# A change to a kernel

A Trainium2 kernel in raw Bass. Each change is traced through the code before it is run; then its result is given, and at the end why.

## The inputs

From the reference program:

~~~python
D_MODEL = 2048
BATCH = 1
SEQ = 256
DEPTH = 1
D_MIX = D_MODEL
D_POOL = D_MIX // 2
POOL_WINDOWS = (2, 4, 8, 16)
N_POOL_GROUPS = len(POOL_WINDOWS)
POOL_GROUP = D_POOL // N_POOL_GROUPS
D_ATTN = D_MIX - D_POOL
HEAD_DIM = 128
N_HEADS = D_ATTN // HEAD_DIM
IDX_HEADS = 16
IDX_DIM = 64
TOPK_MAX = 256
Q_BLOCK = 128
D_FF = 5632
CONV_WIDTH = 3
EPS = 1e-6
D_IN = D_POOL + 3 * D_ATTN + IDX_HEADS * IDX_DIM + IDX_DIM + IDX_HEADS
DEPTH_2 = 2
N_MIXERS = 2
N_FOX_LAYERS = (DEPTH_2 + 1) // 2
N_RET_LAYERS = DEPTH_2 // 2
FOX_HEAD_DIM = 128
FOX_HEADS = D_MODEL // FOX_HEAD_DIM
FOX_WIDTH = FOX_HEADS * FOX_HEAD_DIM
FOX_BLOCK = 128
FOX_IN_COLS = 4 * FOX_WIDTH + FOX_HEADS
RET_QK_DIM = 256
RET_HEADS = D_MODEL // RET_QK_DIM
RET_V_DIM = 2 * RET_QK_DIM
RET_QK_WIDTH = RET_HEADS * RET_QK_DIM
RET_V_WIDTH = RET_HEADS * RET_V_DIM
RET_CHUNK = 128
RET_IN_COLS = 2 * RET_QK_WIDTH + 2 * RET_V_WIDTH
ROPE_BASE = 10000.0
LN_EPS = 1e-5
GN_EPS = 1e-6
QK_EPS = 1e-6
def setup_inputs(seed=0):
    out = dict(first_inputs(seed))
    for name, value in second_inputs(seed + 1).items():
        if name != "x":
            out[name + "_2"] = value
    return out
def setup_inputs(seed=0):
    import zlib
    import numpy as np
    out = dict(_drawn_inputs(seed))
    spreads = {}
    factors = {'pool_scale': 4.675,
     'q_norm_g': 8.0,
     'k_norm_g': 8.0,
     'ffn_norm_g': 4.061,
     'conv_b': 8.0,
     'fox_b_f_2': 3.858,
     'fox_q_gain_2': 8.0,
     'fox_k_gain_2': 8.0}
    for name, (base, spread) in spreads.items():
        noise = np.random.default_rng([zlib.crc32(name.encode()), seed]).standard_normal(out[name].shape)
        drawn = base * np.exp(spread * noise) if base else spread * noise
        out[name] = jnp.asarray(drawn.astype(out[name].dtype))
    for name, factor in factors.items():
        out[name] = (out[name] * factor).astype(out[name].dtype)
    return out
~~~

## The kernel

This version passes the check below. Parts that the changes do not touch are left out, as marked.

~~~python
import numpy as np
import concourse.bass as bass
from concourse import mybir
from contextlib import ExitStack
F32 = mybir.dt.float32
F32R = mybir.dt.float32r
ALU = mybir.AluOpType
ACT = mybir.ActivationFunctionType
AX = mybir.AxisListType.X
P = 128
S = 256
TOK = S // P
D = 2048
# ... lines 14 to 18 left out
HD = 128
# ... lines 20 to 41 left out
FOX_HEADS = 16
GROUP = 4
# ... lines 44 to 46 left out
RET_GROUPS = RET_HEADS // RET_PAIR
# ... lines 48 to 51 left out
STRIDE, TAIL_STRIDE = 5, 2
TAIL = 3 * TAIL_STRIDE + 6
# ... lines 54 to 59 stand in the diff
L1_BLOCKS = 2 + 1 + 2 + 3 + 8 + 3 + 4 + 8
FFN_IN, FFN_OUT = 2 * CH, NOUT * 2
# ... lines 62 to 69 left out
RET_B = FOX_B + 1 + FOX_GROUPS * 9 + 4
# ... lines 71 to 73 left out
class Count:
    def __init__(self, base, per=0, i=None):
        if isinstance(i, int):
            base, per, i = base + per * i, 0, None
        self.base, self.per, self.i = base, per, i
    def at(self, k=0, times=1):
        v = (self.base + k) * times
        return v if self.i is None else self.i * (self.per * times) + v
    def plus(self, k):
        return Count(self.base + k, self.per, self.i)
    def over(self, n):
        return Count(self.base // n, self.per // n, self.i)
    def some(self):
        return self.i is not None or self.base > 0
def constants():
    pen = np.zeros((P, 3 * P), np.float32)
# ... lines 90 to 110 left out
def mixers_kernel(nc, x, x_cols, w_in_narrow, fox_w_forget, w_in, pool_w, w_out, w_up, w_down, fox_w_in, fox_b_f, fox_w_out,
# ... lines 112 to 114 left out
    with ctx:
        def sb(name, shape, dt=F32):
            return ctx.enter_context(nc.sbuf_tensor(name, shape, dt))
        def sem(name):
            return ctx.enter_context(nc.semaphore(name))
# ... lines 120 to 130 left out
        qk = sb("qk", [P, TOK, 8, HD])
        tmp = sb("tmp", [P, 4 * COL])
        qT = sb("qT", [P, 2, S])
        kT = sb("kT", [P, 2, S])
# ... lines 135 to 140 left out
        pen = sb("pen", [P, 3 * P])
        top8 = sb("top8", [P, 2, 8])
        w_idx = sb("w_idx", [P, TOK, IDX_HEADS])
        ident = sb("ident_sb", [P, P])
# ... lines 145 to 148 left out
        gains = sb("gains", [P, 80])
# ... lines 150 to 168 left out
        spare = z[:, 4:6, :, :].rearrange("p b t c -> p (b t c)")
# ... lines 170 to 181 left out
        def part(at, *shape):
# ... lines 183 to 189 left out
        th = part(4112, 4, S)
        gbc = part(0, 2, D)
        att_gain, xT = arena[:, 0:KT], part(KT, KT, S)
        decay_rows = arena[:, 0:FOX_HEADS * S]
# ... lines 194 to 199 stand in the diff
        v_lo = rounded("v_lo", arena_at, RET_PAIR, TOK, COL)
        s_hi, s_lo = (rounded(n, arena_at + D * 4 + k * 3 * P * 4, 3 * P) for k, n in enumerate(("s_hi", "s_lo")))
        acc_banks = ctx.enter_context(nc.psum_tensor("acc", [P, 4, COL], F32))
        mix_banks = ctx.enter_context(nc.psum_tensor("mix", [P, 4, COL], F32))
# ... lines 204 to 210 stand in the diff
        drained = [sem("drained0"), sem("drained1")]
# ... lines 212 to 238 left out
        want, got, added, pc = sem("power_want"), sem("power_got"), sem("power_added"), sem("power_const")
# ... lines 240 to 250 stand in the diff
                self.normal, self.y_sb = sem(p + "normal"), sem(p + "y_sb")
                self.y_mm, self.y_hi, self.y_lo = sem(p + "y_mm"), sem(p + "y_hi"), sem(p + "y_lo")
        att, fox = Att("att_"), Att("fox_")
# ... lines 254 to 260 stand in the diff
                                                         for n in ("copied", "turned", "up", "aff", "c1", "conv"))
# ... lines 262 to 380 left out
        def _(pool):
            def load(dst, src, s):
                pool.dma_start(dst, src).then_inc(s, 16)
# ... lines 384 to 429 left out
            pool.wait_ge(fox.biased, FOX_HEADS)
# ... lines 431 to 438 left out
            pool.wait_ge(r_o_mm, RET_HEADS)
# ... lines 440 to 450 left out
        def _(pe):
            def mm(o, l, r, start, stop):
                return nc.tensor.matmul(o, l, r, start=start, stop=stop)
# ... lines 454 to 577 left out
            def forget_block(g, blk):
# ... lines 579 to 583 left out
                for k in range(KT):
                    w = w_hi[:, g.base % SPLIT, k * FORGET_PAD:k * FORGET_PAD + n]
                    mm(o, w, x_hi[:, k, :], k == 0, False)
                    done = mm(o, w, x_lo[:, k, :], False, k == KT - 1)
                done.then_inc(used, 1)
# ... lines 589 to 594 stand in the diff
                    for a in range(2):
                        for t in range(TOK):
                            c = a * S + t * P
# ... lines 598 to 609 stand in the diff
                    if h > 0:
                        pe.wait_ge(A.p_sb, n.at())
                    for c in range(3):
                        done = nc.tensor.transpose(M[2][:, c * P:(c + 1) * P], p_sb[:, c * P:(c + 1) * P], ident[:])
                    done.then_inc(A.p_mm, 1)
                elif what == "V":
# ... lines 616 to 618 left out
                    if h > 0:
                        pe.wait_ge(*((A.y_sb, n.at()) if A is fox else (A.y_lo, n.at())))
                    v = z[:, 2, :, h * HD:(h + 1) * HD]
# ... lines 622 to 632 stand in the diff
                    if s < 8:
                        out_slot(g, blk, y0, 4, s)
# ... lines 635 to 641 left out
            def columns_block(g, free, banks, step, slot=0, phase=None, halved=False, first=FIRST_HALF):
                def part(c, order):
# ... lines 644 to 689 left out
                for c in range(CH):
# ... lines 691 to 698 left out
                    if halved and c == CH - 2:
                        part(c, halves[0])
                        pe.wait_ge(lo_done, g.at(c + 2))
                        part(c + 1, halves[0]).then_inc(half_done, 1)
# ... lines 703 to 714 left out
            def spread(s):
                if s == 13:
                    pe.wait_ge(v_full, 16)
                    pe.wait_ge(d_full, 1)
                    mm(acc[1][0][:, 0:S], ones[:], diag, True, True).then_inc(rbc_mm, 1)
# ... lines 720 to 775 left out
            def scales(s):
                if s == 4:
                    block_out(pe, Count(FFN_B))
                    pe.wait_ge(d_full, 2)
                    mm(acc[0][0][:, 0:S], ones[:], diag, True, True).then_inc(rbc_mm, 1)
# ... lines 781 to 804 left out
            def forget(s):
# ... lines 806 to 816 left out
            for b in range(1, 3):
                in_block(Count(FOX_0 + 1 + 8 * b), Count(FOX_B + 1 + b), forget, 8 * b)
            gate_block(Count(FOX_0 + 25), Count(FOX_B + 4), forget, 24)
            per = FOX_IN + FOX_OUT
            def fox_group(i):
# ... lines 822 to 828 stand in the diff
                pe.wait_ge(fox.y_lo, n.at(4))
                if i < FOX_GROUPS - 1:
                    out_blocks(g.plus(32), blk.plus(5), 0, 4, none, 0)
                    return
                step = att_slots(fox, Count(FOX_HEADS - 4), Count(FOX_GROUPS - 1), blk.plus(5), TAIL_STRIDE)
                att_tail(g.plus(32), blk.plus(5), 0, step, 4, (fox.y_lo, FOX_HEADS), 3)
# ... lines 835 to 865 stand in the diff
                        mm(M[bank][:], sh, vh, c < 2, False)
                        mm(M[bank][:], sh, vl, False, False)
                        done = mm(M[bank][:], sl, vh, False, c != 1)
                    done.then_inc(r_o_mm, 1)
                elif what == "Y":
                    pe.wait_ge(r_y, n.at(1))
                    for k in range(4):
                        for t in range(TOK):
# ... lines 874 to 880 stand in the diff
                        if s - stride * h in RET_AT:
                            ret_step(RET_AT[s - stride * h], n.plus(h), h, group, blk0)
                return step
# ... lines 884 to 892 left out
            def ret_group(i):
# ... lines 894 to 896 left out
                group = Count(-1, 1, i) if not last else Count(RET_GROUPS - 2)
# ... lines 898 to 941 left out
        def _(act):
            def a_(o, i_, f, **kw):
                return nc.scalar.activation(o, i_, f, **kw)
            def split(g, k):
# ... lines 946 to 954 left out
                a_(hi, raw[:, g.base % RAW, :], ACT.Copy).then_inc(hi_done, 1)
            def drain(g, blk, zb, free=(), rms=False, to=z):
                act.wait_ge(used, g.at())
                for s, v in free:
                    act.wait_ge(s, v)
                par = blk.base % 2
                for t in range(TOK):
                    done = a_(to[:, zb, t, :], acc[par][t][:], ACT.Copy, **({"scale": rs[:, t:t + 1]} if rms else {}))
                done.then_inc(drained[par], 1)
            def xt_out(phase, j):
                if phase == 3 and j == 0:
                    for k in range(2):
# ... lines 967 to 970 left out
                        a_(x_hi[:, k, :], M[3 * k][:, 0:S], ACT.Identity, scale=gains[:, G_LG + k:G_LG + k + 1],
                           bias=gains[:, G_LB + k:G_LB + k + 1]).then_inc(xt_hi if k else ln_first_hi, 1)
                    return
                if phase == 3:
# ... lines 975 to 977 left out
                    for k in range(2):
                        c = 2 * j + k
                        done = a_(tq[:, j % 2, k * S:(k + 1) * S], M[j % 4][:, k * S:(k + 1) * S], ACT.Identity,
                                  scale=gains[:, G_LG + c:G_LG + c + 1], bias=gains[:, G_LB + c:G_LB + c + 1])
# ... lines 982 to 995 left out
                for k in range(2):
                    c = 2 * j + k
                    src = M[j % 4][:, k * S:(k + 1) * S] if phase else xT[:, c, :]
                    done = a_(x_hi[:, c, :], src, ACT.Copy, scale=gain[:, c:c + 1])
                done.then_inc(xt_hi, 1)
            def squares(phase, t):
# ... lines 1002 to 1026 left out
            def slots(g, n, step, s0=0):
                for s in range(s0, s0 + n):
                    split(g, s - s0 + LEAD)
                    step(s)
            none = lambda s: None
            def att_step(A, what, n, h, gq, gk):
                if what == "E":
                    act.wait_ge(A.qk_mm, n.at(1))
                    if h > 0:
                        act.wait_ge(A.s_mm, n.at())
                    a_(qT[:, 0, :], M[0][:, 0:S], ACT.Copy, scale=gains[:, gq:gq + 1])
                    a_(kT[:, 0, :], M[0][:, S:2 * S], ACT.Copy, scale=gains[:, gk:gk + 1]).then_inc(A.qk_sb, 1)
                elif what == "P":
                    act.wait_ge(A.maxed, n.at(1))
                    if h > 0:
                        act.wait_ge(A.p_mm, n.at())
                    for t in range(TOK):
                        c = slice(t * P, (1 + 2 * t) * P)
                        done = a_(p_sb[:, c], s_sb[:, c], ACT.Exp, bias=nmax[:, t:t + 1], accum_out=sums[:, t:t + 1])
                    done.then_inc(A.exped, 1)
                elif what == "C":
                    act.wait_ge(A.p_mm, n.at(1))
# ... lines 1049 to 1063 stand in the diff
                    if s < 8:
                        split(g, s + LEAD)
# ... lines 1066 to 1076 left out
            act.dma_start(gains[:, 0:VECTORS], vectors).then_inc(g_full, 16)
            act.wait_ge(ones_set, 1)
            a_(sums[:], ones[:, 0:TOK], ACT.Copy)
            def by_halves(j):
                for k in range(KC):
# ... lines 1082 to 1087 left out
                    a_(w_hi[:, j, c], raw[:, j, c], ACT.Copy).then_inc(hi_done if k else first_hi, 1)
            def copy_low(out, banks, g, done):
                act.wait_ge(*g)
                a_(out, banks[:, :, S:2 * S], ACT.Copy).then_inc(done, 1)
            def spread(s):
# ... lines 1093 to 1097 left out
                if s == 15:
                    act.wait_ge(rbc_mm, 1)
                    a_(rbc, acc[1][0][:, 0:S], ACT.Copy).then_inc(rbc_sb, 1)
# ... lines 1101 to 1110 left out
            a_(kwT[0:NARROW, :], acc[0][0][0:NARROW, 0:S], ACT.Copy).then_inc(drained[0], 1)
# ... lines 1112 to 1131 left out
            drain(Count(42), Count(5), 0, rms=True)
            slots(Count(42), 8, pool_step, 8)
            drain(Count(50), Count(6), 1, rms=True)
            slots(Count(50), 8, pool_step, 16)
            drain(Count(58), Count(7), 2, [(pooled, 2)], rms=True)
# ... lines 1137 to 1141 left out
            drain(Count(82), Count(16), 0, [(att.normed, 1)], rms=True)
            slots(Count(82), 8, step, 8)
            drain(Count(90), Count(17), 1, rms=True)
            slots(Count(90), 8, step, 16)
            drain(Count(98), Count(18), 2, [(att.y_mm, 4)], rms=True)
# ... lines 1147 to 1150 left out
            def copy_out(g, pair, a, banks):
# ... lines 1152 to 1154 left out
                a_(up[a][:, :, 2:S + 2], banks[:, :, S:2 * S], ACT.Copy).then_inc(u_copied[a], 1)
            def up_drain(g, blk, pair, a):
                drain(g, blk, a, [(u_turned[a], pair.at(-1))] if pair.plus(-1).some() else [], rms=True)
# ... lines 1158 to 1177 left out
            def tanh(pair):
                act.wait_ge(u_conv[0], pair.at(0, 2) + 2)
                a_(flat(th), flat(conv[0]), ACT.Tanh, scale=0.5).then_inc(u_tanh, 1)
            def high(n, y0, f=0, nf=4):
                act.wait_ge(u_act, n.at(1))
                a_(flat(y_hi[:, y0 + f:y0 + f + nf, :]), flat(conv[1][:, f:f + nf, :]), ACT.Copy).then_inc(u_hi, 1)
            def gate_part(pair, g):
                def step(s):
                    if s == 0:
                        copy_out(g, pair, 0, mix_banks)
                    elif s in (1, 2):
                        affine(pair, 0, (2 * s - 2, 2 * s - 1))
                    elif s == 5:
                        tanh(pair)
                return step
            def gate_rows(pair):
                def step(s):
                    if s >= 1:
                        place(pair, 0, s - 1)
                return step
            def value_rows(pair):
                def step(s):
                    if s == 0:
                        place(pair, 0, 7)
                    else:
                        place(pair, 1, s - 1)
                    if 2 <= s < 6:
                        affine(pair, 0, (s - 2,))
                    elif s == 7:
                        tanh(pair)
                return step
            def rows_end(pair, y0):
                def step(s):
                    if s == 0:
                        place(pair, 1, 7)
                    elif s in (1, 2):
                        affine(pair, 1, (2 * s - 2, 2 * s - 1))
                    elif s == 6:
                        high(pair, y0)
# ... lines 1217 to 1239 left out
            def scales(s):
                if s == 0:
                    copy_out(Count(FFN_0 + 8), Count(0), 0, acc_banks)
                elif s == 4:
                    act.wait_ge(rbc_mm, 2)
                    a_(rbc, acc[0][0][:, 0:S], ACT.Copy).then_inc(rbc_sb, 1)
# ... lines 1246 to 1263 left out
            drain(g.plus(8), Count(FOX_B), 0)
            def forget(s):
# ... lines 1266 to 1269 left out
                if s == 9:
                    block_out(act, Count(FOX_B + 1))
                    a_(fT[:, 1, :], fT[:, 0, :], ACT.Abs).then_inc(f_step, 1)
                    act.wait_ge(f_step, 1)
                    a_(fT[:, 1, :], fT[:, 1, :], ACT.Exp, scale=-1.0).then_inc(f_step, 1)
                    act.wait_ge(f_step, 2)
                    a_(fT[:, 2, :], fT[:, 1, :], ACT.Ln, bias=1.0).then_inc(f_step, 1)
            def tanh_gate(gated, zb, t_sem, n, blk):
                block_out(act, blk)
                if n.some():
                    act.wait_ge(gated, n.at())
                a_(tmp[:, 0:TOK * COL], z[:, zb, :, :].rearrange("p t c -> p (t c)"), ACT.Tanh, scale=0.5)\
                    .then_inc(t_sem, 1)
            slots(g.plus(8), 1, none)
            def gate_low(g, blk, i, n):
                f = 2 * ((blk.base + n) % 2)
# ... lines 1286 to 1294 stand in the diff
            tanh_gate(fox.gated, 3, fox.tanh, Count(0), Count(FOX_B + 5))
            per = FOX_IN + FOX_OUT
# ... lines 1297 to 1310 stand in the diff
                gate_low(g.plus(32), blk.plus(3), i, 1)
                tanh_gate(fox.gated, 3, fox.tanh, Count(i), blk.plus(4))
            for i in range(1, FOX_GROUPS - 1):
                fox_group(i)
                slots(Count(FOX_0 + 1 + FOX_IN - per + 32, per, i), 8, none)
# ... lines 1316 to 1329 left out
            def ret_slots(n, y=y_hi, stride=RET_STRIDE):
                def step(s):
                    h, r = s // stride, s % stride
# ... lines 1333 to 1345 stand in the diff
                        for t in range(TOK):
                            done = a_(y_sb[:, t, :], tmp[:, (2 + t) * COL:(3 + t) * COL], ACT.Copy, scale=rstd[:, t:t + 1])
                        done.then_inc(r_y, 1)
                    elif r == 7:
                        act.wait_ge(r_y_mm, m.at(1))
                        for k in range(2):
                            done = a_(y[:, 4 * h + 2 * k:4 * h + 2 * k + 2, :].rearrange("p k s -> p (k s)"),
                                      M[2 + k][:], ACT.Copy, scale=0.5)
                        done.then_inc(r_hi, 1)
                return step
            g = Count(RET_0)
# ... lines 1357 to 1363 stand in the diff
                drain(g.plus(8 * b + 8), Count(RET_B + b), b)
                if b >= 4:
                    tanh_gate(r_gated, b, r_tanh, Count(b - 4), Count(RET_B + b))
            per = RET_IN + RET_OUT
# ... lines 1368 to 1374 stand in the diff
                    if b in (2, 3):
                        drain(g.plus(8 * b + 8), blk.plus(b), b - 2, free.get(b, ()), to=v_hi)
                        continue
                    drain(g.plus(8 * b + 8), blk.plus(b), b, free.get(b, ()))
# ... lines 1379 to 1389 left out
        def _(v):
            V = nc.vector
            def link(ins):
                dve_n[0] += 1
                ins.then_inc(dve, 1)
                v.wait_ge(dve, dve_n[0])
            class Chain:
                def __init__(self, s, n, per):
                    self.s, self.n, self.per, self.k = s, n, per, 0
                def link(self, ins):
                    self.k += 1
                    ins.then_inc(self.s, 1)
                    v.wait_ge(self.s, self.n.at(0, self.per) + self.k)
# ... lines 1403 to 1453 left out
            def xt_out(phase, j):
# ... lines 1455 to 1462 left out
                for k in range(2):
                    c = 2 * j + k
                    src = M[j % 4][:, k * S:(k + 1) * S] if phase else xT[:, c, :]
# ... lines 1466 to 1487 left out
            def slots(g, n, step=lambda s: None, s0=0):
                for s in range(s0, s0 + n):
                    split(g, s - s0 + LEAD)
                    step(s)
# ... lines 1492 to 1508 left out
            def norm_qk(A, link, part, zr, k):
                t = part % 2
                q = z[:, 0:2, t, :]
                if part < 2:
# ... lines 1513 to 1518 left out
                    if part == 1:
                        V.tensor_scalar(ssq[:], ssq[:], 1.0 / HD, None, ALU.mult).then_inc(want, 1)
                else:
                    if part == 2:
                        v.wait_ge(got, k.at(1))
                    done = V.tensor_tensor(qk[:, t, :, :].rearrange("p (b h) c -> p b h c", b=2),
# ... lines 1525 to 1534 stand in the diff
                        for t in range(TOK):
                            c = slice(t * P, (1 + 2 * t) * P)
                            done = V.tensor_tensor(mask[:, c], causal[:, c],
                                                   arena[:, bass.ds((head0 + h) * S, (t + 1) * P)], ALU.subtract)
                        done.then_inc(A.biased, 1)
                    elif r == 1:
                        v.wait_ge(A.s_mm, m.at(1))
# ... lines 1542 to 1569 left out
                    elif r == (5 if forget else 4):
                        v.wait_ge(A.y_hi, m.at(1))
                        y = y_att if forget else M[3][:, 0:S]
# ... lines 1573 to 1578 stand in the diff
                return step
            def last_out(g, blk, phase):
# ... lines 1581 to 1646 left out
            def spread(s):
# ... lines 1648 to 1653 left out
                if s == 12:
                    v.wait_ge(got, 1)
                    v.wait_ge(v_full, 16)
                    for t in range(TOK):
                        done = V.tensor_scalar(diag[:, t * P:(t + 1) * P], ident[:], rs[:, t:t + 1], None, ALU.mult)
# ... lines 1659 to 1665 stand in the diff
                    block_out(v, Count(2))
                    v.wait_ge(rbc_sb, 1)
# ... lines 1668 to 1723 left out
                def at(x, p, back=0):
                    return x[:, f:4, p - back:p - back + S]
# ... lines 1726 to 1770 left out
            def norm_step(A, link, zr, s0, k, at=(0, 1, 3, 4)):
                def step(s):
                    if s - s0 in at:
                        norm_qk(A, link, at.index(s - s0), zr, k)
                return step
            def both(one, two):
                def step(s):
                    one(s)
                    two(s)
                return step
# ... lines 1781 to 1820 left out
            def gated(pair):
# ... lines 1822 to 1834 left out
                def step(s):
                    if s == 0:
                        columns_out(blk, 1, 0, mix_banks)
                        scale_rows(0)
                    elif s in (2, 4):
                        taps_of(pair, 0, s // 2 - 1)
                    elif s == 6:
                        gated(pair)
                return step
            def gate_rows(pair, blk):
                def step(s):
                    if s == 0:
                        turn(blk, pair, 0)
                return step
            def value_rows(pair, blk):
                def step(s):
                    if s == 0:
                        turn(blk, pair, 1)
                    elif s in (4, 6):
                        taps_of(pair, 0, s // 2 - 2)
                return step
            def rows_end(pair, y0):
                def step(s):
                    if s == 0:
                        gated(pair)
                    elif s in (2, 4):
                        taps_of(pair, 1, s // 2 - 1)
                    elif s == 5:
                        product(pair)
                    elif s == 7:
                        low(pair, y0)
                return step
            def last_value(pair, blk):
                def step(s):
                    if s == 0:
                        columns_out(blk, 1, 1, acc_banks)
                        scale_rows(1)
                    elif s == 2:
                        taps_of(pair, 1, 0)
                    elif s == 3:
                        product(pair, 0, 2)
                    elif s == 4:
                        taps_of(pair, 1, 1)
                        low(pair, 0, 0, 2)
                    elif s == 5:
                        product(pair, 2, 2)
                    elif s == 7:
                        low(pair.plus(1), 0, 2, 2)
# ... lines 1883 to 1940 left out
            def forget(s):
                if s == 10:
                    v.wait_ge(f_step, 3)
                    link(V.scalar_tensor_tensor(fT[:, 3, :], fT[:, 0, :], 0.0, fT[:, 2, :], ALU.min, ALU.subtract))
                    V.tensor_tensor_scan(cT, fT[:, 3, :], fT[:, 4, :], 0.0, ALU.add, ALU.add).then_inc(c_ready, 1)
                    v.wait_ge(c_ready, 1)
# ... lines 1947 to 1954 stand in the diff
                v.wait_ge(t_sem, n)
# ... lines 1956 to 1966 left out
            gate(fox.tanh, fox.gated, 3, 1)
            v.wait_ge(decay_full, 16)
# ... lines 1969 to 1975 stand in the diff
                slots(g.plus(31), 1, step, 31)
                gate_sum(Count(FOX_B + 9 - 9, 9, i), i, 1)
                gate(fox.tanh, fox.gated, 3, i + 1)
# ... lines 1979 to 2008 left out
            normalise(2 * COL, COL)
# ... lines 2010 to 2015 stand in the diff
                    if s == 18:
                        block_out(v, zr)
                    m = rp.rearrange("p (x a h c) -> p x a h c", x=4, a=2, h=2)
                    src = z[:, a, t, :].rearrange("p (h f c) -> p h f c", h=2, f=2)
                    cos = rot[:, 0, t:t + 1, :].to_broadcast([P, 2, P])
                    sin = rot[:, 1, t:t + 1, :].to_broadcast([P, 2, P])
                    V.tensor_tensor(m[:, 0, a], src[:, :, 0, :], cos, ALU.mult)
                    V.tensor_tensor(m[:, 1, a], src[:, :, 1, :], sin, ALU.mult)
                    V.tensor_tensor(m[:, 2, a], src[:, :, 0, :], sin, ALU.mult)
                    ch.link(V.tensor_tensor(m[:, 3, a], src[:, :, 1, :], cos, ALU.mult))
                    dst = qk[:, t, 4 * a:4 * a + 4, :].rearrange("p (h f) c -> p h f c", h=2)
                    V.tensor_tensor(dst[:, :, 0, :], m[:, 0, a], m[:, 1, a], ALU.subtract)
                    done = V.tensor_tensor(dst[:, :, 1, :], m[:, 2, a], m[:, 3, a], ALU.add)
                    if s < 24:
                        ch.link(done)
                    else:
                        done.then_inc(r_rot, 1)
                        v.wait_ge(r_rot, group.at(1))
                return step
            def ret_slots(n, head0, yh=y_hi, yl=y_lo, stride=RET_STRIDE):
                def step(s):
# ... lines 2037 to 2040 left out
                    if r == 2:
                        v.wait_ge(r_s_mm, m.at(1))
                        if h > 0:
                            v.wait_ge(r_o_mm, m.at())
# ... lines 2045 to 2048 left out
                        V.tensor_tensor(s_lo[:], s_sb[:], s_hi[:], ALU.subtract).then_inc(r_st, 1)
                    elif r == 4:
                        v.wait_ge(r_o_mm, m.at(1))
                        if h > 0:
                            v.wait_ge(r_y, m.at())
# ... lines 2054 to 2064 left out
                        done.then_inc(r_t, 1)
# ... lines 2066 to 2075 left out
                def step(s):
                    if s in (V_LO_AT, V_LO_AT + 8):
                        h = (s - V_LO_AT) // 8
                        block_out(v, blk.plus(h))
                        for t in range(TOK):
                            done = V.tensor_tensor(v_lo[:, h, t, :], acc[blk.plus(h).base % 2][t][:], v_hi[:, h, t, :], ALU.subtract)
                        done.then_inc(r_v_lo, 1)
# ... lines 2083 to 2097 left out
            st = rotate(Count(0), Count(RET_B + 1))
# ... lines 2099 to 2103 left out
            def ret_group(i, tail=lambda s: None):
                g = Count(RET_0 + RET_IN - per, per, i)
                st = ret_slots(Count(-2, 2, i), i * 2 - 2)
# ... lines 2107 to 2181 left out
def kernel(**inputs):
# ... lines 2183 to 2194 left out
    forget = columns(np.asarray(inputs["fox_w_in_2"])[0, :, 4 * D:4 * D + FOX_HEADS])
    padded = np.zeros((P, KT, FORGET_PAD), np.float32)
    padded[:, :, 0:FOX_HEADS] = forget
    arrays["in_fox_w_forget"] = padded.reshape(P, -1)
    for name in NAMES:
# ... lines 2200 to 2206 stand in the diff
    for name, a in arrays.items():
# ... lines 2208 to 2212 left out
~~~

## The check

Each version is built for the chip and then run in the instruction-level simulator with its race detector on. The run must end, and the outputs must be finite and agree with the reference within bounds. A version can fail by a data race, a semaphore race, a deadlock, NaN or inf, wrong values, a read of memory that it has not written, or a refusal by the build. The simulator fills memory that was never written with NaN and refuses most reads of bytes that still belong to an earlier tile.

## Change 1, to the kernel above

~~~diff
--- before.py
+++ after.py
@@ -54,6 +54,9 @@
 HALF_AT = 8
 RET_STRIDE, RET_TAIL_STRIDE = 10, 8
 V_LO_AT = 25
+TURN_AT, RET_TURN_AT = 26, 29
+TURN_PER_SLOT = 3
+HEAD_LATE = 1
 QUAD = 32
 OUT_PARTS = ((0, 0, D // 2), (0, D // 2, D // 2), (1, 0, D // 2), (1, D // 2, COL), (1, 3 * COL, COL))
 L1_CHUNKS = 16 + 2 + 16 + 24 + 16 + 24 + 8 + 8
@@ -194,6 +197,14 @@
         c_dram = nc.dram_tensor("forget_sums", [FOX_HEADS, S], F32)
         rp = arena[:, 4096:6144]
         up_turned = z[:, 2:4, :, :].rearrange("p a t (f b c) -> p a t f b c", f=4, b=P // QUAD)
+        qkT = qk[:].rearrange("p t h c -> p (t h c)").rearrange("p (g s) -> p g s", g=8)
+        def squares_of(buffer):
+            return buffer.rearrange("p (t g b c) -> p t g b c", t=TOK, g=8, b=P // QUAD)
+        fox_turned, ret_turned = squares_of(spare), squares_of(rp)
+        def square(squares, k, g0, n):
+            b, a = k % 4, k // 4
+            out = qkT[QUAD * b:QUAD * (b + 1), g0:g0 + n, :].rearrange("p g (t a c) -> p t a g c", t=TOK, a=4)[:, :, a]
+            return out, squares[QUAD * a:QUAD * (a + 1), :, g0:g0 + n, b, :]
         def rounded(name, at, *shape):
             return nc.alloc_sbuf_tensor_at(name, [P, *shape], F32R, offset=at)
         v_hi = rounded("v_hi", z_at + 2 * TOK * COL * 4, RET_PAIR, TOK, COL)
@@ -204,7 +215,8 @@
         acc = [[acc_banks[:, 2 * b + t, :] for t in range(TOK)] for b in range(2)]
         M = [mix_banks[:, b, :] for b in range(4)]
         G_FFN, G_POOL, G_Q, G_K, G_FQ, G_FK, G_LG, G_LB = 0, 16, 24, 25, 26, 27, 28, 44
-        VECTORS = 60
+        G_FOX4 = 60
+        VECTORS = 68
         raw_full = [sem(f"raw_full{k}") for k in range(RAW)]
         hi_done, lo_done = sem("hi_done"), sem("lo_done")
         used = sem("used")
@@ -240,11 +252,13 @@
         W_RET = 4 + FOX_GROUPS + 1
         class Att:
             def __init__(self, p):
-                self.normed = sem(p + "normed")
                 self.gated = sem(p + "gated")
                 self.tanh = sem(p + "tanh")
                 self.masked, self.inverse = sem(p + "masked"), sem(p + "inverse")
-                self.qk_mm, self.qk_sb = sem(p + "qk_mm"), sem(p + "qk_sb")
+                if p == "fox_":
+                    self.turned, self.q_moved, self.k_moved = (sem(p + n) for n in ("turned", "q_moved", "k_moved"))
+                else:
+                    self.normed, self.qk_mm, self.qk_sb = (sem(p + n) for n in ("normed", "qk_mm", "qk_sb"))
                 self.biased = sem(p + "biased")
                 self.s_mm, self.maxed, self.exped = sem(p + "s_mm"), sem(p + "maxed"), sem(p + "exped")
                 self.p_mm, self.p_sb = sem(p + "p_mm"), sem(p + "p_sb")
@@ -254,7 +268,7 @@
         r_rot, r_gated, r_tanh = sem("r_rot"), sem("r_gated"), sem("r_tanh")
         r_chain, r_rot_chain, fox_norm = sem("r_chain"), sem("r_rot_chain"), sem("fox_norm")
         dec_full, ln_full = sem("dec_full"), sem("ln_full")
-        r_qk_mm, r_qk_sb, r_s_mm, r_st, r_o_mm = (sem("r_" + n) for n in ("qk_mm", "qk_sb", "s_mm", "st", "o_mm"))
+        r_turned, r_moved, r_s_mm, r_st, r_o_mm = (sem("r_" + n) for n in ("turned", "moved", "s_mm", "st", "o_mm"))
         r_v_lo, r_s_parts = sem("r_v_lo"), sem("r_s_parts")
         r_t, r_y, r_y_mm, r_hi, r_lo = (sem("r_" + n) for n in ("t", "y", "y_mm", "hi", "lo"))
         u_copied, u_turned, u_up, u_aff, u_c1, u_conv = ([sem(f"u_{n}{a}") for a in range(2)]
@@ -589,6 +603,8 @@
             none = lambda s: None
             def att_step(A, what, n, h, group, blk0):
                 if what == "T":
+                    if A is fox:
+                        return
                     pe.wait_ge(A.normed, group.at(1))
                     if h > 0:
                         pe.wait_ge(A.qk_sb, n.at())
@@ -598,12 +614,17 @@
                             done = nc.tensor.transpose(M[0][:, c:c + P], qk[:, t, a * GROUP + h, :], ident[:])
                     done.then_inc(A.qk_mm, 1)
                 elif what == "S":
-                    pe.wait_ge(A.qk_sb, n.at(1))
+                    if A is fox:
+                        pe.wait_ge(A.q_moved, group.at(1))
+                        pe.wait_ge(A.k_moved, group.at(1))
+                    else:
+                        pe.wait_ge(A.qk_sb, n.at(1))
+                    q, k = (qkT[:, h, :], qkT[:, GROUP + h, :]) if A is fox else (qT[:, 0, :], kT[:, 0, :])
                     if h > 0:
                         pe.wait_ge(A.maxed, n.at())
                     for t in range(TOK):
                         o = M[1][:, t * P:(1 + 2 * t) * P]
-                        done = mm(o, qT[:, 0, t * P:(t + 1) * P], kT[:, 0, 0:(t + 1) * P], True, True)
+                        done = mm(o, q[:, t * P:(t + 1) * P], k[:, 0:(t + 1) * P], True, True)
                     done.then_inc(A.s_mm, 1)
                 elif what == "PT":
                     pe.wait_ge(A.normal, n.at(1))
@@ -622,11 +643,11 @@
                     mm(M[3][:, 0:S], v[:, 0, :], pT[:, 0:2 * P], True, False)
                     mm(M[3][:, P:S], v[:, 1, :], pT[:, 2 * P:3 * P], False, True).then_inc(A.y_mm, 1)
             ATT_AT = {0: "T", 1: "S", 3: "PT", 4: "V"}
-            def att_slots(A, n, group, blk0, stride=STRIDE):
+            def att_slots(A, n, group, blk0, stride=STRIDE, late=0):
                 def step(s):
                     for h in range(GROUP):
-                        if s - stride * h in ATT_AT:
-                            att_step(A, ATT_AT[s - stride * h], n.plus(h), h, group, blk0)
+                        if s - late - stride * h in ATT_AT:
+                            att_step(A, ATT_AT[s - late - stride * h], n.plus(h), h, group, blk0)
                 return step
             def att_tail(g, blk, y0, step, y0_last, lo, phase):
                 for s in range(TAIL):
@@ -822,7 +843,7 @@
                 g = Count(FOX_0 + 1 + FOX_IN - per, per, i)
                 blk = Count(FOX_B + 6 - 9, 9, i)
                 n = Count(-4, 4, i)
-                step = att_slots(fox, n, Count(i - 1), blk)
+                step = att_slots(fox, n, Count(i - 1), blk, STRIDE, HEAD_LATE)
                 for b in range(3):
                     in_block(g.plus(8 * b), blk.plus(b), step, 8 * b)
                 gate_block(g.plus(24), blk.plus(3), step, 24)
@@ -835,31 +856,23 @@
             for i in range(1, FOX_GROUPS):
                 fox_group(i)
             def ret_step(what, n, h, group, blk0):
-                if what == "T":
+                if what == "S":
                     if h == 0:
                         all_out(pe, blk0)
-                    pe.wait_ge(r_rot, group.at(1))
-                    if h > 0:
-                        pe.wait_ge(r_y, n.at())
-                    for a in range(2):
-                        for dt in range(2):
-                            for t in range(TOK):
-                                c = dt * S + t * P
-                                src = qk[:, t, 4 * a + 2 * h + dt, :]
-                                done = nc.tensor.transpose(M[a][:, c:c + P], src, ident[:])
-                    done.then_inc(r_qk_mm, 1)
-                elif what == "S":
-                    pe.wait_ge(r_qk_sb, n.at(1))
+                    pe.wait_ge(r_moved, group.at(1))
                     if h > 0:
                         pe.wait_ge(r_lo, n.at())
+                    q, k = qkT[:, 2 * h:2 * h + 2, :], qkT[:, 4 + 2 * h:6 + 2 * h, :]
                     for dt in range(2):
-                        mm(M[2][:, 0:S], kT[:, dt, 0:P], qT[:, dt, :], dt == 0, dt == 1)
+                        mm(M[2][:, 0:S], k[:, dt, 0:P], q[:, dt, :], dt == 0, dt == 1)
                     for dt in range(2):
-                        done = mm(M[2][:, S:S + P], kT[:, dt, P:S], qT[:, dt, P:S], dt == 0, dt == 1)
+                        done = mm(M[2][:, S:S + P], k[:, dt, P:S], q[:, dt, P:S], dt == 0, dt == 1)
                     done.then_inc(r_s_mm, 1)
                 elif what == "O":
                     pe.wait_ge(r_st, n.at(1))
                     pe.wait_ge(r_v_lo, n.at(1))
+                    if h > 0:
+                        pe.wait_ge(r_t, n.at())
                     for c, bank, t in ((0, 0, 0), (1, 1, 0), (2, 1, 1)):
                         sh, sl = s_hi[:, c * P:(c + 1) * P], s_lo[:, c * P:(c + 1) * P]
                         vh, vl = v_hi[:, h, t, :], v_lo[:, h, t, :]
@@ -874,7 +887,7 @@
                             c = (k % 2) * S + t * P
                             done = nc.tensor.transpose(M[2 + k // 2][:, c:c + P], y_sb[:, t, k * P:(k + 1) * P], ident[:])
                     done.then_inc(r_y_mm, 1)
-            RET_AT = {0: "T", 2: "S", 4: "O", 7: "Y"}
+            RET_AT = {2: "S", 4: "O", 7: "Y"}
             def ret_slots(n, group, blk0, stride=RET_STRIDE):
                 def step(s):
                     for h in range(RET_PAIR):
@@ -1049,15 +1062,45 @@
                     if h > 0:
                         act.wait_ge(A.y_mm, n.at())
                     a_(pT, M[2][:, 0:3 * P], ACT.Copy).then_inc(A.p_sb, 1)
-            def att_slots(A, n, gq, gk, y0, gated, stride=STRIDE):
+            def att_slots(A, n, gq, gk, y0, gated, stride=STRIDE, late=0):
                 def step(s):
+                    s = s - late
                     for h in sorted(range(GROUP), key=lambda h: (s - stride * h != 2, h)):
                         m, r = n.plus(h), s - stride * h
-                        if r in (0, 2, 3):
+                        if r in ((2, 3) if gated else (0, 2, 3)):
                             att_step(A, {0: "E", 2: "P", 3: "C"}[r], m, h, gq, gk)
                         elif r == (5 if gated else 4):
                             act.wait_ge(*((A.y_sb, m.at(1)) if gated else (A.y_mm, m.at(1))))
                             a_(y_hi[:, y0 + h, :], y_att if gated else M[3][:, 0:S], ACT.Copy).then_inc(A.y_hi, 1)
+                return step
+            def fox_move(group):
+                def step(s):
+                    for k in range((s - TURN_AT) * TURN_PER_SLOT, (s + 1 - TURN_AT) * TURN_PER_SLOT):
+                        if not 0 <= k < 16:
+                            continue
+                        if k == 0:
+                            act.wait_ge(fox.turned, group.at(1, TOK))
+                        out, src = square(fox_turned, k, 0, GROUP)
+                        a = k // 4
+                        done = a_(out, src, ACT.Copy,
+                                  scale=gains[QUAD * a:QUAD * (a + 1), G_FOX4 + k % 4:G_FOX4 + k % 4 + 1])
+                        if k == 15:
+                            done.then_inc(fox.q_moved, 1)
+                return step
+            def ret_move(group):
+                def step(s):
+                    if RET_TURN_AT <= s < RET_TURN_AT + 8:
+                        for k in range(2 * (s - RET_TURN_AT), 2 * (s - RET_TURN_AT) + 2):
+                            if k == 0:
+                                act.wait_ge(r_turned, group.at(1, TOK))
+                            done = a_(*square(ret_turned, k, 0, 8), ACT.Copy)
+                        if k == 15:
+                            done.then_inc(r_moved, 1)
+                return step
+            def both(one, two):
+                def step(s):
+                    one(s)
+                    two(s)
                 return step
             def att_tail(g, step, after=none):
                 for s in range(TAIL):
@@ -1286,9 +1329,9 @@
                 copy_low(gate_cols[:, f:f + 2, :], acc_banks[:, f:f + 2, :], (used, g.at()) if n else (half_done, 3 + i),
                          half_copied)
             for b in range(1, 3):
-                slots(g.plus(1 + 8 * b), 8, forget, 8 * b)
+                slots(g.plus(1 + 8 * b), 8, both(forget, fox_move(Count(0))), 8 * b)
                 drain(g.plus(9 + 8 * b), Count(FOX_B + 1 + b), b)
-            slots(g.plus(25), 7, none)
+            slots(g.plus(25), 7, fox_move(Count(0)), 24)
             gate_low(g.plus(33), Count(FOX_B + 4), 0, 0)
             slots(g.plus(32), 1, none)
             gate_low(g.plus(33), Count(FOX_B + 4), 0, 1)
@@ -1297,14 +1340,14 @@
             def fox_group(i):
                 g = Count(FOX_0 + 1 + FOX_IN - per, per, i)
                 blk = Count(FOX_B + 6 - 9, 9, i)
-                step = att_slots(fox, Count(-4, 4, i), G_FQ, G_FK, 0, True)
+                step = both(att_slots(fox, Count(-4, 4, i), G_FQ, G_FK, 0, True, STRIDE, HEAD_LATE), fox_move(Count(0, 1, i)))
                 slots(g, 8, step)
-                drain(g.plus(8), blk, 0, [(fox.normed, i)])
+                drain(g.plus(8), blk, 0, [(fox.turned, i * TOK)])
                 slots(g.plus(8), 8, step, 8)
                 drain(g.plus(16), blk.plus(1), 1)
                 slots(g.plus(16), 8, step, 16)
                 drain(g.plus(24), blk.plus(2), 2, [(fox.y_mm, i * 4)])
-                slots(g.plus(24), 7, none)
+                slots(g.plus(24), 7, fox_move(Count(0, 1, i)), 24)
                 act.wait_ge(fox.y_sb, 4 * i)
                 gate_low(g.plus(32), blk.plus(3), i, 0)
                 slots(g.plus(31), 1, none)
@@ -1333,13 +1376,7 @@
                     if h >= RET_PAIR:
                         return
                     m = n.plus(h)
-                    if r == 0:
-                        act.wait_ge(r_qk_mm, m.at(1))
-                        if h > 0:
-                            act.wait_ge(r_s_mm, m.at())
-                        a_(qT[:].rearrange("p k s -> p (k s)"), M[0][:], ACT.Copy)
-                        a_(kT[:].rearrange("p k s -> p (k s)"), M[1][:], ACT.Copy).then_inc(r_qk_sb, 1)
-                    elif r == 6:
+                    if r == 6:
                         act.wait_ge(r_t, m.at(1))
                         if h > 0:
                             act.wait_ge(r_y_mm, m.at())
@@ -1357,7 +1394,7 @@
             first_block(3, g)
             drain(g.plus(8), Count(RET_B), 0)
             for b in range(1, 6):
-                slots(g.plus(8 * b), 8, none, 8 * b)
+                slots(g.plus(8 * b), 8, ret_move(Count(0)), 8 * b)
                 if b in (2, 3):
                     drain(g.plus(8 * b + 8), Count(RET_B + b), b - 2, to=v_hi)
                     continue
@@ -1368,7 +1405,7 @@
             def ret_group(i, tail):
                 g = Count(RET_0 + RET_IN - per, per, i)
                 blk = Count(RET_B + 6 - 10, 10, i)
-                step = ret_slots(Count(-2, 2, i))
+                step = both(ret_slots(Count(-2, 2, i)), ret_move(Count(0, 1, i)))
                 free = {0: [(r_rot, i)], 2: [(r_o_mm, i * 2 - 1)], 3: [(r_o_mm, i * 2)], 4: [(r_t, i * 2)]}
                 for b in range(6):
                     slots(g.plus(8 * b), 8, step, 8 * b)
@@ -1525,10 +1562,14 @@
                                            q.rearrange("p b (h c) -> p b h c", c=HD),
                                            rstd[:, 8 * t:8 * t + 8].rearrange("p (b h c) -> p b h c", b=2, c=1)
                                            .to_broadcast([P, 2, GROUP, HD]), ALU.mult)
-                    if part == 3:
+                    if A is fox:
+                        link(done)
+                        V.transpose(fox_turned[:, t].rearrange("p g b c -> p (g b c)"),
+                                    qk[:, t, :, :].rearrange("p h c -> p (h c)")).then_inc(fox.turned, 1)
+                    elif part == 3:
                         done.then_inc(A.normed, 1)
-            NORM_LINKS = 4
-            def att_slots(A, n, y0, forget, head0, mask, stride=STRIDE):
+            NORM_LINKS = 6
+            def att_slots(A, n, y0, forget, head0, mask, stride=STRIDE, late=0):
                 def one(h, r):
                     m = n.plus(h)
                     if r == 0 and forget:
@@ -1573,6 +1614,7 @@
                         low = V.tensor_tensor(y_lo[:, y0 + h, :], y, y_hi[:, y0 + h, :], ALU.subtract)
                         low.then_inc(A.y_lo, 1)
                 def step(s, parts=range(6)):
+                    s = s - late
                     for h in sorted(range(GROUP), key=lambda h: (s - stride * h != 2, h)):
                         if s - stride * h in parts:
                             one(h, s - stride * h)
@@ -1659,7 +1701,8 @@
                     done.then_inc(d_full, 1)
             first_block(0, Count(0))
             v.wait_ge(g_full, 16)
-            link(V.tensor_scalar(gains[:, G_FQ:G_FQ + 1], gains[:, G_FQ:G_FQ + 1], HD ** -0.5, None, ALU.mult))
+            link(V.scalar_tensor_tensor(gains[:, G_FOX4:G_FOX4 + 4], gains[:, G_FOX4:G_FOX4 + 4], HD ** -0.5,
+                                        gains[:, G_FOX4 + 4:G_FOX4 + 8], ALU.mult, ALU.mult))
             slots(Count(8), 10, spread, 8)
             def indexer(s):
                 if s == 1:
@@ -1947,8 +1990,19 @@
                 if s == 12:
                     v.wait_ge(f_mm, 1)
                     link(V.tensor_copy(c_nat[:], M[0][:, 0:TOK * FOX_HEADS]))
+            def k_move(group):
+                def step(s):
+                    for k in range((s - TURN_AT) * TURN_PER_SLOT, (s + 1 - TURN_AT) * TURN_PER_SLOT):
+                        if not 0 <= k < 16:
+                            continue
+                        if k == 0:
+                            v.wait_ge(fox.turned, group.at(1, TOK))
+                        done = V.tensor_copy(*square(fox_turned, k, GROUP, GROUP))
+                        if k == 15:
+                            done.then_inc(fox.k_moved, 1)
+                return step
             def group_norm(group, zr):
-                return norm_step(fox, Chain(fox_norm, group, NORM_LINKS).link, zr, 18, group.plus(4))
+                return both(norm_step(fox, Chain(fox_norm, group, NORM_LINKS).link, zr, 18, group.plus(4)), k_move(group))
             first_group = both(forget, group_norm(Count(0), Count(FOX_B + 2)))
             slots(g.plus(9), 23, first_group, 8)
             def gate(t_sem, g_sem, zb, n):
@@ -1969,7 +2023,7 @@
             per = FOX_IN + FOX_OUT
             def fox_group(i):
                 g = Count(FOX_0 + 1 + FOX_IN - per, per, i)
-                step = both(att_slots(fox, Count(-4, 4, i), 0, True, i * 4 - 4, pen),
+                step = both(att_slots(fox, Count(-4, 4, i), 0, True, i * 4 - 4, pen, STRIDE, HEAD_LATE),
                             group_norm(Count(0, 1, i), Count(FOX_B + 7 - 9, 9, i)))
                 slots(g, 31, step)
                 gate_sum(Count(FOX_B + 9 - 9, 9, i), i, 0)
@@ -2010,6 +2064,10 @@
             def rotate(group, zr):
                 ch = Chain(r_rot_chain, group, 7)
                 def step(s):
+                    if s in (26, 28):
+                        t = (s - 26) // 2
+                        V.transpose(ret_turned[:, t].rearrange("p g b c -> p (g b c)"),
+                                    qk[:, t, :, :].rearrange("p h c -> p (h c)")).then_inc(r_turned, 1)
                     if s not in (18, 20, 22, 24):
                         return
                     a, t = (s - 18) // 4, (s - 18) // 2 % 2
@@ -2200,7 +2258,8 @@
         arrays[f"in_{name}"] = np.ascontiguousarray(inputs[name])
     arrays["in_vectors"] = np.ascontiguousarray(np.concatenate([np.asarray(v).reshape(-1, P) for v in (
         inputs["ffn_norm_g"], inputs["pool_scale"], inputs["q_norm_g"], inputs["k_norm_g"],
-        inputs["fox_q_gain_2"], inputs["fox_k_gain_2"], inputs["ln_gain_2"][0], inputs["ln_bias_2"][0])]).T)
+        inputs["fox_q_gain_2"], inputs["fox_k_gain_2"], inputs["ln_gain_2"][0], inputs["ln_bias_2"][0])]
+        + [np.tile(np.asarray(inputs[n]).reshape(-1, QUAD), (1, P // QUAD)) for n in ("fox_q_gain_2", "fox_k_gain_2")]).T)
     taps = np.concatenate([np.asarray(inputs["conv_w"]), np.asarray(inputs["conv_b"])[None]])
     arrays["in_taps"] = np.ascontiguousarray(taps.reshape(4, -1, P).transpose(2, 0, 1).reshape(P, -1))
     arrays.update({f"const_{k}": a for k, a in constants().items()})
~~~

### Trace

1. The diff, hunk by hunk.
- New constants: TURN_AT 26, RET_TURN_AT 29, TURN_PER_SLOT 3, HEAD_LATE 1.
- `qkT` is a view of `qk` as [P, 8, 256]. `fox_turned` lies over `spare` (z blocks 4 and 5), `ret_turned` over `rp` (arena 4096 to 6144). `square` pairs a source quadrant with a destination quadrant.
- `G_FOX4` = 60 and VECTORS goes from 60 to 68.
- fox gains `turned`, `q_moved`, `k_moved` and loses `normed`, `qk_mm`, `qk_sb`. Retention gets `r_turned` and `r_moved` in place of `r_qk_mm` and `r_qk_sb`.
- PE: fox "T" returns at once and "S" waits on the moved semaphores. The retention "T" is gone, "S" waits on `r_moved`, and "O" gains a wait on `r_t`.
- ACT: the "E" step is dropped for fox. `fox_move` and `ret_move` are added and passed to several `slots` calls.
- DVE: transposes are added to `norm_qk` and `rotate`, `k_move` is added, NORM_LINKS is 6, and the gain product changes.
- Host: eight more vector columns.

2. Does the square arithmetic give a full transpose? The DVE transpose works on 32x32 blocks, as the Trainium skill's VectorE page says. So squares[32a+i, t, g, b, j] holds token 128t+32a+j, dim 32b+i. `square` writes `qkT[32b.., g, (t a c)]` at index a, from `squares[32a.., :, g, b, :]`. Both sides are [32, 2, n, 32]. The destination becomes qkT[32b+i, g, 128t+32a+j], which is the wanted layout, and k = 0..15 covers every (a, b) pair.

3. Is the gain right? The input lanes are 32a+i and the column is G_FOX4 + b. The host tiles 4 rows of 32 four times, so lane p of column b holds gain[32b + p%32]. The DVE product multiplies q gain, k gain and HD ** -0.5, and all of it rides on q. The scores stay the same. `gains` has 80 columns and 68 are loaded.

4. Are the aliased bytes of `qk` free when the moves begin? ACT waits `fox.turned` at `group.at(1, TOK)` = 2(i+1), and each `V.transpose` increments once per t. Both transposes have therefore read `qk`. For the other direction, PE's last fox "S" is at s = 1+1+15 = 17. DVE waits `A.s_mm` in r == 1, also at s = 17, before `norm_qk` at 18. That order holds.

5. Chain count. The old per-group count was 4. `link(done)` is now called in parts 2 and 3, which makes 6 and matches `NORM_LINKS = 6`.

6. Does every move run? This has to be counted by slot. `fox_move` at slot s covers k from (s-26)*3 to (s-25)*3 - 1.
- s=26: 0, 1, 2
- s=27: 3, 4, 5
- s=28: 6, 7, 8
- s=29: 9, 10, 11
- s=30: 12, 13, 14
- s=31: 15 (16 and 17 are skipped by `continue`)

The increment is under `if k == 15: done.then_inc(fox.q_moved, 1)`, so it needs s = 31.

7. Which s values does ACT hand to `fox_move`? `slots(g, n, step, s0)` runs `for s in range(s0, s0 + n)`. For the first group:
- `slots(g.plus(1 + 8 * b), 8, both(forget, fox_move(Count(0))), 8 * b)` with b = 1, 2 gives s = 8..23.
- `slots(g.plus(25), 7, fox_move(Count(0)), 24)` gives s = 24..30.
- `slots(g.plus(32), 1, none)` fills the last slot with `none`, and its s is 0.

No call passes s = 31. Moves 0 to 14 are issued, move 15 is not, and `fox.q_moved` stays 0.

8. Could another printed line make up for it? In `fox_group(i)` the calls `slots(g, 8, step)`, `slots(g.plus(8), 8, step, 8)` and `slots(g.plus(16), 8, step, 16)` give s = 0..23. `slots(g.plus(24), 7, fox_move(Count(0, 1, i)), 24)` gives 24..30, and then `slots(g.plus(31), 1, none)` again runs without the move. The closure is bound to one group, and no later group picks up the missing k. The only printed increment of `q_moved` is the k == 15 one.

9. Who waits? PE in fox "S": `pe.wait_ge(A.q_moved, group.at(1))`. At i = 1 the group is `Count(i - 1)` = 0, so the value needed is 1. It is issued at s = 2 of the first `fox_group` (late 1, h = 0, offset 1). The semaphore is 0, so PE stops there. DVE then waits `A.s_mm` at its own s = 2. ACT's P step, at s = 3, needs `A.maxed`. PE's weight slots no longer advance either, so nothing moves.

10. The DVE side, for comparison. `slots(g, 31, step)` followed by `slots(g.plus(31), 1, step, 31)` does reach s = 31 in `fox_group`. In the first group `slots(g.plus(9), 23, first_group, 8)` gives s = 8..30, and the call for slot 31 is not among the printed lines. Whether `k_moved` reaches 1 there is open. The ACT fault does not depend on it.

11. Retention. `ret_move` issues 2 per slot from 29 to 36, and k = 15 comes at s = 36. ACT's blocks b = 1..5 give s = 8..47, so `r_moved` is raised. Before the next rotate overwrites `rp` at s = 18, `block_out(v, zr)` waits for a drain that ACT issues after its moves. The Trainium skill's ScalarE queue is strict FIFO, so this holds. PE's "O" waits `r_t` for h > 0, which protects banks 0 and 1 now that "T" is gone. Nothing fails here.

12. Could something fail before the stall? The printed new accesses up to that point are the DVE transposes into `spare` and moves 0..14; each transpose is ordered behind its `qk` write by `link(done)`, and the moves behind the transposes by `turned`. Whether `spare` has another tenant then is in lines left out. PE never reads `qkT` before the stalled wait, so the missing square cannot surface as NaN first. The forecast is a hang: `fox.q_moved` is never incremented, since 5 slots of 3 moves make 15 of 16, and this holds on every schedule.

Verdict before the run: it deadlocks (chance of passing: 3 in 100).

### Result

The version deadlocked.

~~~text
DeadlockException: Deadlock detected!
simulate(): machine quiescent with 11 timeline(s) still parked — deadlock:
  The program has branches, so an instruction said to be still to come may never run.
  Core 0: PE is stuck at I-6168 (EventSemaphore, just before kernel.py:467): fox_q_moved (Sem205) is 0 and must be >= 1. Nothing found on this core adds to it.
  Core 0: PL is stuck at I-1688 (TensorTensor, kernel.py:402): power_want (Sem178) is 5 and must be >= 6. DVE I-17046 (TensorScalarPtr, kernel.py:1557) would add 1, but comes 68 instructions after I-16933, where DVE is stuck; 9 more instructions would add to it.
  Core 0: SP is stuck at I-18775 (FusedRegOps, just before kernel.py:304): lo_done (Sem105) is 417 and must be >= 418. DVE I-16940 (TensorTensor, kernel.py:1453) would add 1, but comes 5 instructions after I-16933, where DVE is stuck; 313 more instructions would add to it.
  Core 0: DVE is stuck at I-16933 (EventSemaphore, just before kernel.py:1591): fox_s_mm (Sem208) is 0 and must be >= 1. PE I-6170 (Matmult, kernel.py:467) would add 1, but comes 2 instructions after I-6168, where PE is stuck; 15 more instructions would add
~~~

## Trying a fix

Steps 6 to 9 found this fault: three moves per slot in slots 26 to 30 leave out move 15. PE at I-6168 thus finds `fox_q_moved` (Sem205) at 0, not 1, and nothing adds to it; DVE at I-16933 waits on `fox_s_mm` behind PE.

~~~diff
--- before.py
+++ after.py
@@ -56,5 +56,5 @@
 V_LO_AT = 25
 TURN_AT, RET_TURN_AT = 26, 29
-TURN_PER_SLOT = 3
+TURN_PER_SLOT = 4
 HEAD_LATE = 1
 QUAD = 32
~~~

Four moves per slot put moves 0 to 15 in slots 26 to 29, which every printed `fox_move` and `k_move` sequence reaches, so `q_moved` and `k_moved` each rise once per group. DVE's unprinted slot 31 of the first group no longer matters. No buffer or semaphore wait changes. The remaining risk is a later fault that the stall hid, such as an order that the removed `qk_sb` wait supplied, or another tenant of `spare`. Chance of passing: 77 in 100.

The patched version passed the check.

The run confirms that four moves per slot let PE pass its wait; the patched version was not run on a chip. The patch cures the fault: move 15 and its signal are now emitted in slot 29. It gives up only the spread of three moves per slot, for ACT and DVE alike. ACT's last slot, which gets `none` in the first group and in `fox_group`, is another place to mend.

## Why change 1 failed

The rule is in the code: a wait for 1 needs an increment that some call really emits. `done.then_inc(fox.q_moved, 1)` sits under a Python `if`, so a slot that no call passes leaves it out of the program. Before the change, ACT's "E" step raised `qk_sb` on its second copy, in slots 0, 5, 10 and 15, which `fox_group` passes. A chip would hang too, since the Trainium skill's page on debugging hangs names unsatisfiable semaphore waits as a cause.

The trace in hindsight. Steps 6 to 9 decided it, and the message bears them out, down to the DVE wait that step 9 predicted. Step 10 left open whether `k_moved` gets its slot 31 in the first group. The patched version does not settle that, because it also brings DVE's last move forward to slot 29. Step 5 takes the old count of 4 links from the constant, as the lines that hold the links are partly left out. Step 12's list of new accesses leaves out the product of the new gain columns, which DVE issues after its wait on `g_full`, not on `turned`; the forecast does not rest on that. Step 12 also left the other users of `spare` open. The pass reports no fault there in the simulator.

To carry over. When work is spread over slots and its last piece carries the semaphore increment, list the slot numbers each engine's calls really pass, including calls that hand over `none`, and check that the last piece falls inside them.
